# A change to a kernel

A Trainium2 kernel in raw Bass. Each change is traced through the code before it is run; then its result is given, and at the end why.

## The inputs

From the reference program:

~~~python
D_MODEL = 1024
BATCH = 1
SEQ = 512
DEPTH = 2
DEC_BATCH = 8
DEC_SEQ = 1
PAST_LEN = 4096
PAGE_SIZE = 128
ML_HEADS = 4
ML_DH = 128
ML_W = ML_HEADS * ML_DH
GLA_HEADS = 4
GLA_DK = 64
GLA_DV = 128
GLA_KW = GLA_HEADS * GLA_DK
GLA_VW = GLA_HEADS * GLA_DV
GLA_RANK = 16
GLA_TAU = 16.0
POOL_GROUPS = 4
POOL_GDIM = 128
POOL_W = POOL_GROUPS * POOL_GDIM
POOL_WINDOWS = (2, 4, 8, 16)
POOL_BUF = 15
N_BRANCH = 3
CHUNK = 64
D_FF = 2816
N_EXPERTS = 8
TOP_K = 2
D_FF_EXPERT = 1408
N_DENSE = (DEPTH + 1) // 2
N_MOE = DEPTH // 2
EPS = 1e-6
NEG = -1e30
IN_SPLITS = (ML_W, ML_W, ML_W, ML_HEADS, ML_HEADS, ML_W,
             GLA_KW, GLA_KW, GLA_VW, GLA_RANK, GLA_VW,
             POOL_W, N_BRANCH * D_MODEL)
D_IN = sum(IN_SPLITS)
kernel_name = 'hybrid_mlstm_gla_pool_decoder_step'
~~~

The reference program's inputs, by name, type and shape:

~~~text
x_prompt: float32 [1, 512, 1024]
x_sample: float32 [8, 1, 1024]
state_mlstm_C: float32 [2, 8, 4, 128, 128]
state_mlstm_n: float32 [2, 8, 4, 128]
state_mlstm_m: float32 [2, 8, 4]
state_gla_S: float32 [2, 8, 4, 64, 128]
state_pool_buf: float32 [2, 8, 15, 512]
norm1_g: float32 [2, 1024]
w_in: float32 [2, 1024, 7192]
mlstm_if_bias: float32 [2, 2, 4]
mlstm_norm_g: float32 [2, 512]
gla_gate_w: float32 [2, 16, 256]
gla_gate_b: float32 [2, 256]
gla_norm_g: float32 [2, 512]
pool_w: float32 [2, 4, 128, 128]
pool_scale: float32 [2, 512]
w_branch: float32 [2, 3, 512, 1024]
w_out: float32 [2, 1024, 1024]
norm2_g: float32 [2, 1024]
ffn_wg: float32 [1, 1024, 2816]
ffn_wu: float32 [1, 1024, 2816]
ffn_wd: float32 [1, 2816, 1024]
router_w: float32 [1, 1024, 8]
moe_wg: float32 [1, 8, 1024, 1408]
moe_wu: float32 [1, 8, 1024, 1408]
moe_wd: float32 [1, 8, 1408, 1024]
final_norm_g: float32 [1024]
~~~

## The kernel

This version passes the check below. Parts that the changes do not touch are left out, as marked.

~~~python
from contextlib import ExitStack
import numpy as np
import concourse.bass as bass
from concourse import mybir
F32 = mybir.dt.float32
F32R = mybir.dt.float32r
ALU = mybir.AluOpType
ACT = mybir.ActivationFunctionType
AX = mybir.AxisListType
P = 128
DEPTH = 2
D = 1024
KT = D // P
NP_TOK, NS_TOK = 512, 8
T = NP_TOK + NS_TOK
HALF = T // 2
TT = NP_TOK // P
H = 4
# ... lines 19 to 22 left out
E = 8
# ... lines 24 to 33 left out
Z_SMALL, Z_GK, Z_GQ, Z_GV, Z_Q, Z_K, Z_V, Z_PU, Z_MO = 0, 1, 3, 5, 9, 13, 17, 21, 25
# ... lines 35 to 42 left out
S_JOB = 3 * FE_TILES
# ... lines 44 to 49 left out
O_MIX = O_OUT + KT
O_DOWN = 2 * F_TILES
O_FFN = O_DOWN + KT
O_LAYER1 = O_MIX + O_FFN
# ... lines 54 to 62 left out
C_ID, C_ONE, C_NEG, C_KEEP, C_SEL, C_INV, C_IOTA = 0, 128, 256, 384, 512, 1024, 1088
# ... lines 64 to 67 left out
class Steps:
    def __init__(self, sem, **phases):
        self.sem, self.end, n = sem, {}, 0
        for name, k in phases.items():
            n += k
            self.end[name] = n
        self.total = n
    def after(self, name, rep=0):
        return rep * self.total + self.end[name]
# ... lines 77 to 80 left out
    before = sum(place(m) == place(n) for m in range(n + 1))
    a_turn = range(MOE0, MOE0 + S_JOB) if n >= MOE0 else range(FF_TURN)
    return 16 * before + j * (16 * sum(place(m) == place(n) for m in a_turn))
def turn(n):
# ... lines 85 to 95 left out
def decoder(nc, slabs, x_in, vectors, if_bias, gate_w, pool_w, consts, ml_m0, ml_n0, ml_C0,
            gla_S0, pool_in, pool_old, y_out, C_p, C_s, n_p, n_s, m_p, m_s, S_p, S_s, pool_u,
            pool_keep, gates_kept):
    ctx = ExitStack()
    def sb(name, shape, dt=F32, where=ctx):
        return where.enter_context(nc.sbuf_tensor(name, shape, dt))
    def sem(name):
# ... lines 103 to 108 stand in the diff
    raw = sb("raw", [P, RAW, KT, P])
    w_hi = sb("w_hi", [P, SPL, KT, P], F32R)
    w_lo = sb("w_lo", [P, SPL, KT, P], F32R)
    con = sb("con", [P, N_CONST])
    vec = sb("vec", [P, DEPTH, N_VEC])
    ifb = sb("ifb", [H, DEPTH, 2])
    sq = sb("sq", [P, 2, T])
    rs = sb("rs", [P, 2, T])
    ident = con[:, C_ID:C_ID + P]
    ones = con[:, C_ONE:C_ONE + P]
    neg_mask = con[:, C_NEG:C_NEG + P]
    keep_mask = con[:, C_KEEP:C_KEEP + P]
    select = con[0:H, C_SEL:C_SEL + H * P].rearrange("k (r c) -> k r c", c=P)
# ... lines 122 to 128 left out
    br = sb("br", [P, 12, T], where=mix)
    gla_in = ExitStack()
    gq = sb("gq", [P, 2, T], where=gla_in)
    gk = sb("gk", [P, 2, T], where=gla_in)
    gv = sb("gv", [P, H, T], where=gla_in)
# ... lines 134 to 148 left out
    w3 = sb("w3", [H, 3, NS_TOK], where=early)
    w3b = sb("w3b", [P, H, 3 * NS_TOK], where=early)
    w3t = sb("w3t", [NS_TOK, 3, H], where=early)
# ... lines 152 to 154 left out
    ea = sb("ea", [P, 2, NS_TOK], where=early)
    gla_mem, gla_a, gla_b, gla_c = ExitStack(), ExitStack(), ExitStack(), ExitStack()
    qz = sb("qz", [P, H, T], where=gla_mem)
# ... lines 158 to 161 left out
    S = sb("S", [P, 2, P], where=gla_a)
# ... lines 163 to 165 left out
    gla_i.close()
    dec = sb("dec", [P, 2, T], where=gla_b)
    gla_b.close()
# ... lines 169 to 180 stand in the diff
    kt = sb("kt", [P, TT, P], where=ml_mem)
    vt = sb("vt", [P, TT, P], where=ml_mem)
    wgt = sb("wgt", [P, TT, NP_TOK], where=ml_mem)
    dm = sb("dm", [P, TT, P], where=ml_mem)
    den = sb("den", [P, NP_TOK], where=ml_mem)
    den2 = sb("den2", [P, NP_TOK], where=ml_mem)
    vw = sb("vw", [P, TT, P], where=ml_mem)
    wcol = sb("wcol", [P, TT], where=ml_mem)
    C_t = sb("C_t", [P, H, P], where=ml_mem)
    n_row = sb("n_row", [1, H * P], where=ml_mem)
# ... lines 191 to 206 stand in the diff
    br_lo = sb("br_lo", [P, 12, T], F32R, where=late)
    mixed = sb("mixed", [P, KT, T], where=late)
    gs = sb("gs", [P, GATE_PLACES, T], where=late)
# ... lines 210 to 276 left out
    small_scaled, gate_scaled = sem("small_scaled"), sem("gate_scaled")
    gain_diag_ready, gain_row_ps, gain_row_ready = sem("gain_diag"), sem("gain_row_ps"), sem("gain_row")
    small_copied = sem("small_copied")
# ... lines 280 to 300 stand in the diff
        pool_phases[f"mm{gi}"] = 1
        pool_phases[f"y{gi}"] = 1
    po = Steps(sem("pool"), **pool_phases)
# ... lines 304 to 310 left out
    rt = Steps(sem("routing"), logits=1, turn=1, lt=2, cmp=2, tie=1, rank=1, sum=1, picks=3, mask=1,
               counted=1, pass1=1, pass2=1, pass3=1, ends=1, first=1, base=1, slot=1, prod=1, sumslot=1,
               index=1, past=1, expert=1, tables=3)
    wt = Steps(sem("shares"), norm=1, mx=1, sub=1, exp=1, tot=1, rtot=1, prob=1, mine=1, p2=1, two=1, rtwo=1,
# ... lines 315 to 333 left out
    def evac(o, j=0):
        return emptied[o % 2], j * FF_TILES + (o // 2 + 1)
# ... lines 336 to 342 left out
        at = N_GATES * l + k
# ... lines 344 to 381 left out
        return ((po.sem, po.after("y3", l)), (st_S, 16 * (l + 1)), (st_Ss, 32 * (l + 1)),
                (st_C, 16 * H * (l + 1)), (st_nm, 48 * (l + 1)), (st_Cs, 16 * H * (l + 1)),
                (st_ns, 16 * (l + 1)))
    @block.sync
    def _(sp):
        sp.dma_start(vec[:], vectors).then_inc(vectors_in, 16)
        def load(n):
# ... lines 389 to 392 left out
            if 0 <= i < N_GATES:
                sp.wait_ge(*evac(l * O_LAYER1 + Z_MO + i))
                sp.dma_start(gates_kept[l, i], sq[:, i % 2]).then_inc(gate_stored[i % 2], 16)
        turns_from = S_MIX + 2 * FF_REST
        for i in range(2):
            half = slice(i * KT // 2, (i + 1) * KT // 2)
            sp.dma_start(x[:, half], x_in[:, half]).then_inc(x_in_half[i], 16)
# ... lines 400 to 413 left out
        with sp.Fori(0, passes_sp) as j:
            own = sp.value_load(jt[:, bass.ds(j, 1)], min_val=0, max_val=(E - 1) * S_JOB)
            after = sp.value_load(jt[:, bass.ds(j + 1, 1)], min_val=0, max_val=(E - 1) * S_JOB)
            for i in range(RAW, S_JOB + RAW):
# ... lines 418 to 420 left out
                sp.dma_start(raw[:, place(n)],
                             slabs[bass.ds(first, 1)].rearrange("o p k c -> p (o k) c")).then_inc(
# ... lines 423 to 430 left out
    def _(pool):
        steps = [0]
        def step(ins):
            ins.then_inc(po.sem, 1)
            steps[0] += 1
            pool.wait_ge(po.sem, steps[0])
        def pool_average(l, gi):
            w, tt_op = WINDOWS[gi], nc.gpsimd.tensor_tensor
            src, shift = br[:, 8 + gi, 0:NP_TOK], 1
            for level in range(gi + 1):
                to = pa[:, level % 2]
# ... lines 442 to 444 left out
            if gi > 0:
                pool.wait_ge(po.sem, po.after(f"mm{gi - 1}", l))
# ... lines 447 to 449 left out
            half = w // 2
# ... lines 451 to 457 left out
            pool.wait_ge(po.sem, po.after(f"y{gi}", l))
        for l in range(DEPTH):
            if l > 0:
                pool.wait_ge(*evac(O_LAYER1 - 1))
                pool.wait_ge(*evac(O_LAYER1 - 2))
            else:
# ... lines 464 to 482 stand in the diff
            pool.wait_ge(pool_loaded, 32 * (l + 1))
            steps[0] = po.total * l
            step(nc.gpsimd.tensor_copy(ext[:, :, :, POOL_BUF], br[:, 8:12, NP_TOK:T]))
# ... lines 486 to 490 left out
            pool.dma_start(n_p[l], n_row[:]).then_inc(st_nm, 16)
            pool.dma_start(m_p[l], row_b[:, NP_TOK - 1:NP_TOK]).then_inc(st_nm, 16)
            pool.dma_start(m_s[l], m_new[:]).then_inc(st_nm, 16)
# ... lines 494 to 511 stand in the diff
                pool.wait_ge(s, n)
            for k in range(N_GATES):
                if k >= GATE_PLACES:
# ... lines 515 to 517 left out
                    else:
                        pool.wait_ge(*evac(l * O_LAYER1 + branch_out(before)))
# ... lines 520 to 522 left out
            if l == 0:
                for k in range(N_GATES - 2, N_GATES):
                    pool.wait_ge(*evac(branch_out(k)))
                nc.gpsimd.memset(zeros[:], 0.0).then_inc(zeros_ready, 1)
                pool.wait_ge(zeros_ready, 1)
                pool.dma_start(slots.rearrange("s d -> (s d)").rearrange("(p n c) -> p n c", p=P, c=ZEROS),
                               zeros[:].unsqueeze(1).to_broadcast([P, 25, ZEROS])).then_inc(
                                   slots_zeroed, 16)
                pool.wait_ge(slots_zeroed, 16)
        def load_rows(first):
            pool.dma_start(rows_in[:], slots[bass.ds(first, P)]).then_inc(rows_loaded, 16)
            for b in range(4):
                pool.dma_start(rest_in[REST * b:REST * (b + 1)],
                               slots[bass.ds(first + P, REST), D // 4 * b:D // 4 * (b + 1)]).then_inc(
# ... lines 537 to 550 left out
        def store_y(j):
            pool.wait_ge(y_main, j + 2)
            pool.dma_start(slots[bass.ds(j * CAP, P)], yt[:, 0]).then_inc(y_stored, 16)
            pool.wait_ge(y_added, j + 2)
            pool.dma_start(slots[bass.ds(j * CAP + P, REST)], yt[0:REST, 1]).then_inc(y_stored, 16)
# ... lines 556 to 579 left out
    def _(act):
        def split_hi(n, j=0):
            act.wait_ge(arrived[place(n)], arrivals(n, j))
            if n >= SPL:
                act.wait_ge(slab_done, j * turn(n) + (n - SPL + 1))
            nc.scalar.activation(w_hi[:, n % SPL], raw[:, place(n)], ACT.Copy).then_inc(hi_ready, 1)
# ... lines 586 to 602 left out
        def inputs(l, nb, ob):
            for i in range(Z_Q):
# ... lines 605 to 607 left out
                if i == 0:
# ... lines 609 to 612 left out
                    nc.scalar.activation(row_i[:], row_i[:], ACT.Identity,
                                         bias=ifb[:, l, 0:1]).then_inc(rows.sem, 1)
                    nc.scalar.activation(row_f[:], row_f[:], ACT.Identity,
                                         bias=ifb[:, l, 1:2]).then_inc(rows.sem, 1)
        def gla(l):
# ... lines 618 to 624 left out
            act.wait_ge(rows.sem, rows.after("abs", l))
            nc.scalar.activation(row_M[:], row_M[:], ACT.Exp, scale=-1.0).then_inc(rows.sem, 1)
# ... lines 627 to 629 left out
            act.wait_ge(rows.sem, rows.after("exp", l))
            nc.scalar.activation(row_M[:], row_M[:], ACT.Ln, bias=1.0).then_inc(rows.sem, 1)
# ... lines 632 to 637 left out
            nc.scalar.activation(ea[:], la[:, :, NP_TOK:T], ACT.Exp, scale=1.0 / 16).then_inc(g.sem, 1)
# ... lines 639 to 643 left out
                                 scale=-1.0 / 16).then_inc(g.sem, 1)
            fill(2)
            for tt in range(TT):
                act.wait_ge(g.sem, g.after("turn", l))
                nc.scalar.activation(gvt[:, tt], ps[:, 4 + tt], ACT.Copy).then_inc(g.sem, 1)
            fill(1)
            for tt in range(TT):
                act.wait_ge(g.sem, g.after("turnk", l))
                nc.scalar.activation(gkt[:, tt], ps[:, 4 + tt, 0:256], ACT.Copy).then_inc(g.sem, 1)
            fill(1)
            for tt in range(TT):
                rep = TT * l + tt
                fill(1)
                act.wait_ge(gc.sem, gc.after("o", rep))
                nc.scalar.activation(br[:, 4:8, token_tile(tt)],
                                     ps[:, 6, :].rearrange("p (h t) -> p h t", t=P),
                                     ACT.Copy).then_inc(gc.sem, 1)
                if tt == 2:
                    act.wait_ge(rows.sem, rows.after("m", l))
                    nc.scalar.activation(row_f[:, 0:NP_TOK], row_b[:, 0:NP_TOK], ACT.Exp,
                                         scale=-1.0).then_inc(rows.sem, 1)
# ... lines 665 to 667 left out
        def mlstm(l):
            act.wait_ge(rows.sem, rows.after("sdiff", l))
            nc.scalar.activation(w3[:], w3[:], ACT.Exp).then_inc(rows.sem, 1)
            fill(4)
            for h in range(H):
                rep = H * l + h
                at = lambda name: act.wait_ge(ml.sem, ml.after(name, rep))
                at("turn")
                nc.scalar.activation(kt[:], ps[:, 4].rearrange("p (a d) -> p a d", d=P),
                                     ACT.Copy).then_inc(ml.sem, 1)
# ... lines 678 to 687 left out
                nc.scalar.activation(C_t[:, h], ps[:, 5, 0:P], ACT.Copy).then_inc(ml.sem, 1)
                nc.scalar.activation(n_row[:, h * P:(h + 1) * P], ps[0:1, 5, P:2 * P],
                                     ACT.Copy).then_inc(ml.sem, 1)
                at("cst")
                nc.scalar.activation(den[:], ps[:, 7], ACT.Abs).then_inc(ml.sem, 1)
                fill(2)
                pool_out(l, h)
# ... lines 695 to 701 stand in the diff
            nc.scalar.activation(halves(br[:, 8 + gi]), ps[:, 4:6, 0:HALF], ACT.Copy,
                                 scale=vec[:, l, V_PS + gi:V_PS + gi + 1]).then_inc(po.sem, 1)
        def head_norm(l):
            act.wait_ge(ds.sem, ds.after("h", H * l + H - 1))
            for t in range(9):
                if t < 8:
# ... lines 708 to 710 left out
                    nc.scalar.activation(q[:, t % 2], br[:, t], ACT.Square).then_inc(hn_sq, 1)
# ... lines 712 to 727 left out
        def fill(k):
            for _ in range(k):
                i, half = divmod(fills[0], 2)
                fills[0] += 1
                if half or i >= N_FILL:
                    continue
                split_hi(fills[1] * LAYER1 + Z_Q + i + 2)
                if i > 0:
                    fill_out(fills[1], i - 1)
        def fill_out(l, i):
# ... lines 738 to 744 left out
            nc.scalar.activation(halves(sq[:, gate % 2]), out_ps(o), ACT.Copy).then_inc(emptied[o % 2], 1)
# ... lines 746 to 748 left out
        def gate_sigmoid(l, k):
            act.wait_ge(gate_scaled, N_GATES * l + k + 1)
            at = gate_back(l, k)[0]
            if H <= k < 2 * H:
                to = mixed[:, k - H]
            else:
                to = gs[:, at]
            nc.scalar.activation(to, gs[:, at], ACT.Sigmoid).then_inc(gate_sig, 1)
        def gates(l):
            for k in range(AHEAD):
                gate_sigmoid(l, k)
            for j in range(2 * H):
# ... lines 761 to 766 left out
                nc.scalar.activation(br_hi[:, j], br[:, j], ACT.Copy).then_inc(br_hi_ready, 1)
                gate_sigmoid(l, j + AHEAD)
        def merge(l, nb, ob):
            def mixed_high(mp):
                act.wait_ge(mix_steps, 16 * l + 4 * (mp + 1))
                for kk in (2 * mp, 2 * mp + 1):
                    nc.scalar.activation(mixed_hi[:, kk], mixed[:, kk], ACT.Copy).then_inc(
# ... lines 774 to 818 left out
        def turned(i, to, of, ready):
# ... lines 820 to 919 left out
    def _(dve):
        tt_op = nc.vector.tensor_tensor
        ts_op = nc.vector.tensor_scalar
        stt_op = nc.vector.scalar_tensor_tensor
        def split_lo(n, j=0):
            dve.wait_ge(hi_ready, j * turn(n) + (n + 1))
# ... lines 926 to 941 left out
        def inputs(l, nb, ob):
            for i in range(Z_Q):
# ... lines 944 to 947 left out
                if i == Z_SMALL:
# ... lines 949 to 954 left out
                    dve.wait_ge(*evac(o))
                    for n_rows, buf in ((H, row_i), (H, row_f), (16, glr)):
                        tt_op(buf[:], buf[:], rs[0:n_rows, 0], ALU.mult).then_inc(small_scaled, 1)
                for first, last, buf, at, scale in ((Z_GK, Z_GQ, gk, 0, None), (Z_GQ, Z_GV, gq, 0, DK ** -0.5),
                                                    (Z_GV, Z_Q, gv, 0, None)):
                    if first <= i < last:
                        to = halves(buf[:, at + i - first])
# ... lines 962 to 966 left out
        def gla(l):
# ... lines 968 to 992 left out
            for h in range(H):
                inc(stt_op(qz[:, h, 0:NP_TOK], gq[:, h // 2, 0:NP_TOK], head_half[:, h % 2:h % 2 + 1],
                           dec[:, h // 2, 0:NP_TOK], ALU.mult, ALU.mult))
                inc(ts_op(qz[:, h, NP_TOK:T], gq[:, h // 2, NP_TOK:T], head_half[:, h % 2:h % 2 + 1],
                          None, ALU.mult))
# ... lines 998 to 1004 stand in the diff
                at = lambda name: dve.wait_ge(gc.sem, gc.after(name, rep))
                inc = lambda ins: ins.then_inc(gc.sem, 1)
                at("att")
                inc(tt_op(att[:], ps[:, 4].rearrange("p (h t) -> p h t", t=P),
                          keep_mask.unsqueeze(1).to_broadcast([P, H, P]), ALU.mult))
                for j in range(2):
                    inc(ts_op(S_in[:, j], S[:, j], ge[:, 0, j, tt:tt + 1], None, ALU.mult))
# ... lines 1012 to 1020 left out
                for j in range(2):
                    inc(stt_op(S[:, j], S[:, j], ge[:, 2, j, tt:tt + 1], Ut[:, j], ALU.mult, ALU.add))
                (rows_sums, rows_maxima, rows_negated, rows_samples)[tt](l)
                fill(1)
        def gla_decode(l):
            for j in range(2):
# ... lines 1027 to 1053 stand in the diff
            ins.then_inc(rows.sem, 1)
        pr, sa = slice(0, NP_TOK), slice(NP_TOK, T)
        def rows_gates(l):
            at, inc = rows_at(l), rows_inc
            at("gates")
            inc(stt_op(row_M[:], row_f[:], -1.0, row_f[:], ALU.mult, ALU.max))
# ... lines 1060 to 1080 left out
        def rows_samples(l):
# ... lines 1082 to 1089 left out
            inc(tt_op(w3[:, 1], m_inter[:], m_new[:], ALU.subtract))
            inc(ts_op(w3[:, 2], m_new[:], -1.0, None, ALU.mult))
        def mlstm_columns(l):
            at, inc = rows_at(l), rows_inc
            fill(4)
            at("turn")
# ... lines 1096 to 1101 stand in the diff
                rep = H * l + h
                at = lambda name: dve.wait_ge(ml.sem, ml.after(name, rep))
                inc = lambda ins: ins.then_inc(ml.sem, 1)
                at("turn")
# ... lines 1106 to 1122 left out
                dve.wait_ge(ml.sem, ml.after("p23", rep))
# ... lines 1124 to 1126 left out
                inc(tt_op(den[:], den[:], ps[:, 4], ALU.max))
                at("maxd")
                inc(nc.vector.reciprocal(den2[:], den[:]))
                at("rec")
# ... lines 1131 to 1187 stand in the diff
                fills[0] += 1
                if half or i >= N_FILL:
                    continue
                split_lo(fills[1] * LAYER1 + Z_Q + i + 2)
                if 1 <= i < 1 + N_QKVU:
                    qkvu_out(fills[1], i - 1)
        def qkvu_out(l, i):
            o = l * O_LAYER1 + Z_Q + i
            out_done(l * LAYER1 + Z_Q + i)
            to, root = halves(qkvu(i)), halves(rs[:, 0])
# ... lines 1198 to 1208 left out
        def gates(l):
# ... lines 1210 to 1214 left out
            for t in range(2 * H, 3 * H):
                nc.vector.tensor_copy(br_hi[:, t], br[:, t]).then_inc(br_hi_ready, 1)
# ... lines 1217 to 1219 left out
            for k in range(2 * H):
                dve.wait_ge(hn_rs, 4 * l + k // 2 + 1)
                gain = vec[:, l, V_ML + k:V_ML + k + 1]
                stt_op(br[:, k], br[:, k], gain, mixed[:, k], ALU.mult, ALU.mult).then_inc(hn_n, 1)
                at = gate_back(l, k)[0]
                dve.wait_ge(hn_n, 3 * H * l + k + max(0, k - H) + 1)
                if k >= H:
                    tt_op(br[:, k], br[:, k], gs[:, at], ALU.mult).then_inc(hn_n, 1)
                    dve.wait_ge(hn_n, 3 * H * l + 2 * k - H + 2)
                dve.wait_ge(gate_sig, N_GATES * l + k + 1)
                tt_op(br[:, k], br[:, k], mixed[:, k - H] if k >= H else gs[:, at], ALU.mult).then_inc(gated, 1)
# ... lines 1231 to 1243 left out
        def branch_lo(l, t):
            dve.wait_ge(br_hi_ready, 12 * l + (t + H) % (3 * H) + 1)
            tt_op(br_lo[:, t], br[:, t], br_hi[:, t].bitcast(F32), ALU.subtract).then_inc(br_lo_ready, 1)
        def branch_outs(l, mp, s):
            n, ob = l * LAYER1 + S_BRANCH + 3 * mp + s, l * O_LAYER1
            for i in range(2):
# ... lines 1250 to 1260 left out
                to = gt[:] if s else mixed[:, 2 * mp + i]
                tt_op(halves(to), out_ps(o), halves(gs[:, at]), ALU.mult).then_inc(
                    emptied[o % 2], 1)
                if s > 0:
                    dve.wait_ge(*evac(o))
                    dve.wait_ge(*evac(ob + branch_out(2 * H + 6 * mp + i)))
# ... lines 1267 to 1346 left out
        def routing():
# ... lines 1348 to 1360 left out
            own = lt[:].unsqueeze(3).to_broadcast([P, 5, E, E])
# ... lines 1362 to 1568 left out
    def _(pe):
        mm = nc.tensor.matmul
        def exact(out, a, b, start=True, stop=True):
            return mm(out, a, b, start=start, stop=stop, skip_group_check=True)
# ... lines 1573 to 1580 left out
        def out_free(o, j=0):
            if o >= 2:
                pe.wait_ge(*evac(o - 2, j))
# ... lines 1584 to 1604 left out
        def gla(l, ob):
# ... lines 1606 to 1613 left out
            pe.wait_ge(*evac(ob + Z_Q - 1))
            pe.wait_ge(*evac(ob + Z_Q - 2))
            pe.wait_ge(g.sem, g.after("qk", l))
            for tt in range(TT):
                for h in range(H):
                    ins = nc.tensor.transpose(ps[:, 4 + tt, h * P:(h + 1) * P], gv[:, h, token_tile(tt)],
                                              ident)
# ... lines 1621 to 1626 stand in the diff
                                              ident)
                ins.then_inc(g.sem, 1)
            fill(1)
            pe.wait_ge(g.sem, g.after("copyk", l))
            for tt in range(TT):
                rep = TT * l + tt
                if tt > 0:
                    pe.wait_ge(gc.sem, gc.after("ns", rep - 1))
# ... lines 1635 to 1640 left out
                ins.then_inc(gc.sem, 1)
                fill(1)
                pe.wait_ge(gc.sem, gc.after("sin", rep))
                for h in range(H):
                    out = ps[:, 6, h * P:(h + 1) * P]
                    exact(out, gvt[:, tt, h * P:(h + 1) * P], att[:, h], True, False)
                    ins = exact(out, S_in[:, h // 2], qz[:, h, token_tile(tt)], False, True)
# ... lines 1648 to 1675 stand in the diff
            pe.wait_ge(rows.sem, rows.after("sexp", l))
            pe.wait_ge(dg.sem, dg.after("oc", 2 * l + 1))
            for tt in range(TT):
                nc.tensor.transpose(ps[:, 4, H * tt:H * tt + H], row_i[:, token_tile(tt)],
                                    ident[0:H, 0:H])
            for a in range(3):
# ... lines 1682 to 1693 stand in the diff
                if h > 0:
                    pe.wait_ge(po.sem, po.after(f"y{h - 1}", l))
                for tt in range(TT):
                    nc.tensor.transpose(ps[:, 4, tt * P:(tt + 1) * P], k[:, h, token_tile(tt)], ident)
                    nc.tensor.transpose(ps[:, 5, tt * P:(tt + 1) * P], v[:, h, token_tile(tt)], ident)
                exact(ps[:, 6], select[:, h], row_M[:, 0:NP_TOK]).then_inc(ml.sem, 1)
# ... lines 1700 to 1725 left out
                pe.wait_ge(ml.sem, ml.after("h", rep))
                pe.wait_ge(po.sem, po.after(f"w{h}", l))
                for hf in range(2):
                    ins = exact(ps[:, 4 + hf, 0:HALF], pw[:, h], pd[:, HALF * hf:HALF * (hf + 1)])
# ... lines 1730 to 1756 stand in the diff
                i = 8 * l + t
                pe.wait_ge(hn_sq, i + 1)
                if t >= 2:
                    pe.wait_ge(hn_ln, i - 1)
                for hf in range(2):
                    ins = exact(ps[:, 4 + 2 * (t % 2) + hf, 0:HALF], ones,
# ... lines 1763 to 1766 left out
        def fill(k):
            for _ in range(k):
                i, half = divmod(fills[0], 2)
                fills[0] += 1
                if i >= N_FILL:
                    continue
                n, o = fills[1] * LAYER1 + Z_Q + i, fills[1] * O_LAYER1 + Z_Q + i
                if not half:
                    slab_ready(n)
                    out_free(o)
                for kk in range(4 * half, 4 * half + 4):
                    ins = tile_product(out_ps(o), n % SPL, kk, h_hi, h_lo, kk, kk == 0, kk == KT - 1)
                if half:
                    ins.then_inc(slab_done, 1)
# ... lines 1781 to 1831 left out
        def turn_tile(i, of, turned):
# ... lines 1833 to 1836 left out
            ins.then_inc(turned, 1)
# ... lines 1838 to 1952 left out
def _slabs(a):
    out = []
    widths = (512, 512, 512, 4, 4, 512, 256, 256, 512, 16, 512, 512, 3072)
    mq, mk, mv, mi, mf, mo, gq, gk, gv, glr, go, pu, gates = np.cumsum((0,) + widths[:-1]).tolist()
    for l in range(DEPTH):
# ... lines 1958 to 1968 left out
        for m in range(0, D, 2 * P):
            half = {(n, c): _columns(wb[n], (c,))[0] for n in range(3) for c in (m, m + P)}
# ... lines 1971 to 2045 left out
        args.append(nc.dram_tensor(name, arrays[name].shape, F32, kind="ExternalInput").ap())
    for name, shape in outs.items():
        args.append(nc.dram_tensor(name, shape, F32, kind="ExternalOutput").ap())
# ... lines 2049 to 2062 left out
~~~

## The check

Each version is built for the chip and then run in the instruction-level simulator with its race detector on. The run must end, and the outputs must be finite and agree with the reference within bounds. A version can fail by a data race, a semaphore race, a deadlock, NaN or inf, wrong values, a read of memory that it has not written, or a refusal by the build. The simulator fills memory that was never written with NaN and refuses most reads of bytes that still belong to an earlier tile.

## Change 1, to the kernel above

~~~diff
--- before.py
+++ after.py
@@ -103,6 +103,9 @@
         return ctx.enter_context(nc.semaphore(name))
     ps = ctx.enter_context(nc.psum_tensor("ps", [P, 8, 512], F32))
     slots = nc.dram_tensor("token_slots", (SLOTS, D), F32).ap()
+    v_rows = nc.dram_tensor("gla_value_rows", (DEPTH, H, NS_TOK, P), F32).ap()
+    kq_rows = nc.dram_tensor("mlstm_key_query_rows", (DEPTH, 2, H, NS_TOK, P), F32).ap()
+    den_rows = nc.dram_tensor("mlstm_reciprocals", (DEPTH, 1, NS_TOK * H), F32).ap()
     x = sb("x", [P, KT, T])
     h_hi = sb("h_hi", [P, KT, T], F32R)
     h_lo = sb("h_lo", [P, KT, T], F32R)
@@ -169,12 +172,12 @@
     att = sb("att", [P, H, P], where=gla_c)
     S_in = sb("S_in", [P, 2, P], where=gla_c)
     Ut = sb("Ut", [P, 2, P], where=gla_c)
+    gv8 = sb("gv8", [NS_TOK, H, P], where=gla_c)
     gla_c.close()
     gla_a.close()
     gd = ExitStack()
-    Ss = sb("Ss", [P, NS_TOK, P], where=gd)
-    gdiag = sb("gdiag", [NS_TOK, 2, NS_TOK, P], where=gd)
-    gt8 = sb("gt8", [NS_TOK, 3, P], where=gd)
+    Ss = sb("Ss", [P, 2, NS_TOK, P], where=gd)
+    vb = sb("vb", [P, 2, NS_TOK, P], where=gd)
     gd.close()
     gla_mem.close()
     ml_mem = ExitStack()
@@ -191,16 +194,15 @@
     ml_mem.close()
     samp = ExitStack()
     Cs = sb("Cs", [P, 2, NS_TOK, P], where=samp)
-    Cq = sb("Cq", [P, NS_TOK, P], where=samp)
-    diag = sb("diag", [NS_TOK, 2, NS_TOK, P], where=samp)
-    tok8 = sb("tok8", [NS_TOK, 3, P], where=samp)
+    kb = sb("kb", [P, 2, NS_TOK, P], where=samp)
+    qb = sb("qb", [P, 2, NS_TOK, P], where=samp)
+    sb("end_of_n_row", [P, NS_TOK], where=samp)
     n_s0 = sb("n_s0", [NS_TOK, H, P], where=samp)
-    nq = sb("nq", [NS_TOK, P], where=samp)
-    n_tmp = sb("n_tmp", [NS_TOK, P], where=samp)
-    dcol = sb("dcol", [NS_TOK, 3], where=samp)
-    rdiag = sb("rdiag", [NS_TOK, NS_TOK], where=samp)
+    kq8 = sb("kq8", [NS_TOK, 2, H, P], where=samp)
+    den8 = sb("den8", [NS_TOK, 3, H], where=samp)
+    rec_b = sb("rec_b", [P, NS_TOK, H], where=samp)
     num8 = sb("num8", [P, NS_TOK], where=samp)
-    vs8 = sb("vs8", [P, NS_TOK], where=samp)
+    vs8 = sb("vs8", [P, H, NS_TOK], where=samp)
     samp.close()
     early.close()
     br_hi = sb("br_hi", [P, 12, T], F32R, where=late)
@@ -280,21 +282,22 @@
     act_scaled, gate_done = sem("act_scaled"), sem("gate_done")
     h_hi_ready, h_lo_ready = sem("h_hi_ready"), sem("h_lo_ready")
     ggw_in, m0_in, n0_in = sem("ggw_in"), sem("m0_in"), sem("n0_in")
-    S_in_s, C_in, pool_loaded = sem("S_in_s"), [sem("C_in0"), sem("C_in1")], sem("pool_loaded")
+    S_in_s, C_in, pool_loaded = [sem("S_in_s0"), sem("S_in_s1")], [sem("C_in0"), sem("C_in1")], sem("pool_loaded")
     st_S, st_C, st_nm, st_Cs, st_ns, st_Ss, st_pu, st_y, st_keep = (
         sem(n) for n in ("st_S", "st_C", "st_nm", "st_Cs", "st_ns", "st_Ss", "st_pu", "st_y", "st_keep"))
     g = Steps(sem("gla"), loga_pe=1, y=2, abs=2, exp=1, ln=1, loga=1, scan=8, diff=8, clip=1, e=5,
-              qk=11, turn=TT, copy=TT, turnk=TT, copyk=TT)
+              qk=11, turn=TT, copy=TT, turnk=TT, copyk=TT + 1)
     gc = Steps(sem("gla_chunk"), att=1, mask=1, sin=2, o=1, ocopy=1, su=4, ns=2)
-    dg = Steps(sem("gla_decode"), turn=1, copy=1, diag=2, decay=1, add=1, o=1, oc=1)
+    dg = Steps(sem("gla_decode"), scaled=2, add=1, o=1, oc=1)
     rows = Steps(sem("rows"), gates=2, abs=2, exp=1, ln=1, logf=1, b=1, a=1, M=1, m=2, enm=1,
-                 inter=1, smax=1, sdiff=3, sexp=1, turn=1, turned=3)
+                 inter=1, smax=1, sdiff=3, sexp=1, turn=1, turned=4)
     ml = Steps(sem("mlstm"), turn=1, copies=2, dm=1, exps=7, scol=1, sc01=1, p01=2, sc23=1, p23=2,
                vw=1, out=1, cst=2, absd=1, maxd=1, rec=1, h=1)
-    ds = Steps(sem("mlstm_decode"), vs=1, turn=1, copy=1, diag=2, carry=1, nt=1, n=1, nq=1, den=1,
-               dabs=1, dmax=1, drec=1, rd=1, add=1, cq=1, num=1, h=1)
-    outer_done, gla_outer_done = sem("outer_done"), sem("gla_outer_done")
-    reciprocals_spread = sem("reciprocals_spread")
+    sn = Steps(sem("sample_norm"), vs=1, nt=1, n=1, nsum=1, nq=1, den=1, dabs=1, dmax=1, drec=1)
+    ds = Steps(sem("mlstm_decode"), scaled=2, add=1, cq=1, num=1, h=1)
+    v_rows_stored, vb_in = sem("v_rows_stored"), [sem("vb_in0"), sem("vb_in1")]
+    kq_rows_stored, den_stored, rec_in = sem("kq_rows_stored"), sem("den_stored"), sem("rec_in")
+    kb_in, qb_in = [sem("kb_in0"), sem("kb_in1")], [sem("qb_in0"), sem("qb_in1")]
     pool_phases = {"ext": 1}
     for gi in range(4):
         pool_phases[f"w{gi}"] = 3 * (gi + 1) + 5
@@ -464,19 +467,25 @@
                 pool.dma_start(pool_keep, pool_old).then_inc(st_keep, 16)
             pool.dma_start(m_s0[:], ml_m0[l]).then_inc(m0_in, 16)
             pool.dma_start(ggw[:], gate_w[l]).then_inc(ggw_in, 16)
+            pool.wait_ge(g.sem, g.after("copyk", l))
+            pool.dma_start(v_rows[l].rearrange("h b e -> b h e"), gv8[:]).then_inc(v_rows_stored, 16)
+            pool.wait_ge(v_rows_stored, 16 * (l + 1))
             pool.wait_ge(gc.sem, gc.after("ns", TT * l + TT - 1))
+            for j in range(2):
+                pool.dma_start(Ss[:, j], gla_S0[l, j]).then_inc(S_in_s[j], 16)
+                for half in range(2):
+                    own = v_rows[l, 2 * j + half].rearrange("b e -> (b e)").unsqueeze(0)
+                    pool.dma_start(vb[64 * half:64 * half + 64, j].rearrange("p b e -> p (b e)"),
+                                   own.to_broadcast([64, NS_TOK * P])).then_inc(vb_in[j], 16)
             pool.dma_start(S_p[l], S[:]).then_inc(st_S, 16)
             for j in range(2):
-                i = 2 * l + j
-                if j == 0:
-                    pool.wait_ge(st_S, 16 * (l + 1))
-                else:
-                    pool.wait_ge(st_Ss, 16 * i)
-                pool.dma_start(Ss[:], gla_S0[l, j]).then_inc(S_in_s, 16)
-                pool.wait_ge(dg.sem, dg.after("oc", i))
-                pool.dma_start(S_s[l, j], Ss[:]).then_inc(st_Ss, 16)
+                pool.wait_ge(dg.sem, dg.after("oc", 2 * l + j))
+                pool.dma_start(S_s[l, j], Ss[:, j]).then_inc(st_Ss, 16)
+            pool.dma_start(n_s0[:], ml_n0[l]).then_inc(n0_in, 16)
             pool.dma_start(pw[:], pool_w[l]).then_inc(pool_loaded, 16)
             pool.dma_start(ext[:, :, :, 0:POOL_BUF], pool_in[l]).then_inc(pool_loaded, 16)
+            pool.wait_ge(rows.sem, rows.after("turned", l))
+            pool.dma_start(kq_rows[l].rearrange("a h b e -> b a h e"), kq8[:]).then_inc(kq_rows_stored, 16)
             for i in range(2):
                 pool.wait_ge(*evac(l * O_LAYER1 + Z_MO - 1 - i))
             pool.dma_start(pool_u[l], br[:, 8:12, NP_TOK - POOL_BUF:T]).then_inc(st_pu, 16)
@@ -494,18 +503,30 @@
             pool.wait_ge(ml.sem, ml.after("h", H * l + H - 1))
             pool.wait_ge(st_C, 16 * H * (l + 1))
             pool.wait_ge(st_nm, 48 * (l + 1))
-            pool.dma_start(n_s0[:], ml_n0[l]).then_inc(n0_in, 16)
+            pool.wait_ge(kq_rows_stored, 16 * (l + 1))
+            def across(to, a, h, landed):
+                own = kq_rows[l, a, h].rearrange("b e -> (b e)").unsqueeze(0)
+                pool.dma_start(to[:, h % 2].rearrange("p b e -> p (b e)"),
+                               own.to_broadcast([P, NS_TOK * P])).then_inc(landed[h % 2], 16)
+            for h in range(2):
+                pool.dma_start(Cs[:, h], ml_C0[l, h]).then_inc(C_in[h], 16)
+                across(kb, 0, h, kb_in)
+                across(qb, 1, h, qb_in)
+            pool.wait_ge(sn.sem, sn.after("drec", l))
+            pool.dma_start(den_rows[l, 0].rearrange("(b h) -> b h", h=H), den8[:, 2]).then_inc(den_stored, 16)
+            pool.wait_ge(den_stored, 16 * (l + 1))
+            pool.dma_start(rec_b[:].rearrange("p b h -> p (b h)"),
+                           den_rows[l].to_broadcast([P, NS_TOK * H])).then_inc(rec_in, 16)
+            pool.dma_start(n_s[l], n_s0[:]).then_inc(st_ns, 16)
             for h in range(H):
                 i = H * l + h
-                if h == 0:
-                    pool.dma_start(Cs[:, 0], ml_C0[l, 0]).then_inc(C_in[0], 16)
-                if h > 0:
-                    pool.wait_ge(st_Cs, 16 * i)
-                if h + 1 < H:
-                    pool.dma_start(Cs[:, (h + 1) % 2], ml_C0[l, h + 1]).then_inc(C_in[(h + 1) % 2], 16)
                 pool.wait_ge(ds.sem, ds.after("h", i))
                 pool.dma_start(C_s[l, h], Cs[:, h % 2]).then_inc(st_Cs, 16)
-            pool.dma_start(n_s[l], n_s0[:]).then_inc(st_ns, 16)
+                if h + 2 < H:
+                    across(kb, 0, h + 2, kb_in)
+                    across(qb, 1, h + 2, qb_in)
+                    pool.wait_ge(st_Cs, 16 * (i + 1))
+                    pool.dma_start(Cs[:, h % 2], ml_C0[l, h + 2]).then_inc(C_in[h % 2], 16)
             pool.wait_ge(st_Cs, 16 * H * (l + 1))
             pool.wait_ge(st_ns, 16 * (l + 1))
             for s, n in mixers_done(l):
@@ -695,7 +716,7 @@
                 fill(1)
             fill(2)
             for h in range(H):
-                fill(5)
+                fill(4)
         def pool_out(l, gi):
             act.wait_ge(po.sem, po.after(f"mm{gi}", l))
             act.wait_ge(st_pu, 16 * (l + 1))
@@ -998,7 +1019,10 @@
             inc(tt_op(gk[:, :, 0:NP_TOK], gk[:, :, 0:NP_TOK], la[:, :, 0:NP_TOK], ALU.mult))
             inc(tt_op(ge[:, 2], ge[:, 0], ge[:, 1], ALU.mult))
             inc(nc.vector.memset(S[:], 0.0))
-            fill(4)
+            fill(2)
+            at("turnk")
+            inc(nc.vector.tensor_copy(gv8[:], ps[0:NS_TOK, 4:8, 256:256 + P]))
+            fill(2)
             at("copyk")
             for tt in range(TT):
                 rep = TT * l + tt
@@ -1027,27 +1051,20 @@
                 rep = 2 * l + j
                 at = lambda name: dve.wait_ge(dg.sem, dg.after(name, rep))
                 inc = lambda ins: ins.then_inc(dg.sem, 1)
-                at("turn")
-                inc(nc.vector.tensor_copy(gt8[:], ps[0:NS_TOK, 4, 0:3 * P].rearrange(
-                    "b (a d) -> b a d", d=P)))
-                at("copy")
-                for half in range(2):
-                    spread(inc, gdiag[:, half], gt8[:, 1 + half])
-                fill(2)
-                dve.wait_ge(S_in_s, 16 * (rep + 1))
-                inc(tt_op(Ss[:], Ss[:], ea[:, j].unsqueeze(2).to_broadcast([P, NS_TOK, P]), ALU.mult))
-                at("decay")
-                dve.wait_ge(gla_outer_done, rep + 1)
-                inc(tt_op(Ss[:].rearrange("p (a b) d -> p a (b d)", a=2), Ss[:].rearrange("p (a b) d -> p a (b d)", a=2),
-                          ps[:, 4:6], ALU.add))
-                fill(2)
+                if j > 0:
+                    dve.wait_ge(dg.sem, dg.after("oc", rep - 1))
+                dve.wait_ge(S_in_s[j], 16 * (l + 1))
+                inc(by_token(Ss[:, j], ea[:, j]))
+                dve.wait_ge(vb_in[j], 32 * (l + 1))
+                inc(by_token(vb[:, j], gk[:, j, NP_TOK:T]))
+                at("scaled")
+                inc(tt_op(Ss[:, j], Ss[:, j], vb[:, j], ALU.add))
+                fill(4)
                 at("o")
                 inc(nc.vector.tensor_copy(br[:, 4 + 2 * j:6 + 2 * j, NP_TOK:T],
                                           ps[:, 6, 0:16].rearrange("p (b h) -> p h b", h=2)))
-        def spread(inc, to, rows8):
-            inc(tt_op(to, rows8.unsqueeze(1).to_broadcast([NS_TOK, NS_TOK, P]),
-                      ident[0:NS_TOK, 0:NS_TOK].unsqueeze(2).to_broadcast([NS_TOK, NS_TOK, P]),
-                      ALU.mult))
+        def by_token(state, factors):
+            return tt_op(state, state, factors.unsqueeze(2).to_broadcast([P, NS_TOK, P]), ALU.mult)
         def rows_at(l):
             return lambda name, more=0: dve.wait_ge(rows.sem, rows.after(name, l) + more)
         def rows_inc(ins):
@@ -1096,6 +1113,7 @@
             inc(nc.vector.tensor_copy(acol[:], ps[:, 4, 0:16].rearrange("p (a h) -> p a h", h=H)))
             inc(nc.vector.tensor_copy(w3t[:], ps[0:NS_TOK, 4, 32:44].rearrange("p (a h) -> p a h", h=H)))
             inc(nc.vector.tensor_copy(w3b[:], ps[:, 5, 0:96].rearrange("p (h w) -> p h w", h=H)))
+            inc(nc.vector.tensor_copy(kq8[:].rearrange("b a h e -> b a (h e)"), ps[0:NS_TOK, 6:8]))
             at("turned")
         def mlstm(l):
             for h in range(H):
@@ -1131,57 +1149,58 @@
                 inc(tt_op(br[:, h, 0:NP_TOK], ps[:, 6], den2[:], ALU.mult))
                 fill(3)
                 at("h")
+        def sample_norms(l):
+            at = lambda name: dve.wait_ge(sn.sem, sn.after(name, l))
+            inc = lambda ins: ins.then_inc(sn.sem, 1)
+            keys, queries = kq8[:, 0], kq8[:, 1]
+            over_heads = lambda w: w.unsqueeze(2).to_broadcast([NS_TOK, H, P])
+            inc(tt_op(vs8[:], v[:, :, NP_TOK:T], w3b[:, :, 0:NS_TOK], ALU.mult))
+            dve.wait_ge(kq_rows_stored, 16 * (l + 1))
+            inc(tt_op(keys, keys, over_heads(w3t[:, 0]), ALU.mult))
+            dve.wait_ge(n0_in, 16 * (l + 1))
+            at("nt")
+            inc(tt_op(n_s0[:], n_s0[:], over_heads(w3t[:, 1]), ALU.mult))
+            at("n")
+            inc(tt_op(n_s0[:], n_s0[:], keys, ALU.add))
+            at("nsum")
+            inc(tt_op(queries, queries, n_s0[:], ALU.mult))
+            at("nq")
+            inc(nc.vector.tensor_reduce(den8[:, 0], queries, AX.X, ALU.add))
+            at("den")
+            inc(stt_op(den8[:, 1], den8[:, 0], -1.0, den8[:, 0], ALU.mult, ALU.max))
+            at("dabs")
+            inc(tt_op(den8[:, 1], den8[:, 1], w3t[:, 2], ALU.max))
+            at("dmax")
+            inc(nc.vector.reciprocal(den8[:, 2], den8[:, 1]))
         def mlstm_decode(l):
             fill(2)
             dve.wait_ge(st_C, 16 * H * (l + 1))
             dve.wait_ge(st_nm, 48 * (l + 1))
-            for i in range(2):
-                dve.wait_ge(*evac(l * O_LAYER1 + Z_PU - 1 - i))
+            sample_norms(l)
             for h in range(H):
-                rep, C_h = H * l + h, Cs[:, h % 2]
+                rep, b = H * l + h, h % 2
+                C_h = Cs[:, b]
                 at = lambda name: dve.wait_ge(ds.sem, ds.after(name, rep))
                 inc = lambda ins: ins.then_inc(ds.sem, 1)
                 if h > 0:
                     dve.wait_ge(ds.sem, ds.after("h", rep - 1))
-                inc(tt_op(vs8[:], v[:, h, NP_TOK:T], w3b[:, h, 0:NS_TOK], ALU.mult))
-                at("turn")
-                inc(nc.vector.tensor_copy(tok8[:], ps[0:NS_TOK, 4, 0:3 * P].rearrange(
-                    "b (a d) -> b a d", d=P)))
-                at("copy")
-                for a in range(2):
-                    spread(inc, diag[:, a], tok8[:, 1 + a])
+                dve.wait_ge(C_in[b], 16 * (rep // 2 + 1))
+                inc(by_token(C_h, w3b[:, h, NS_TOK:2 * NS_TOK]))
+                dve.wait_ge(kb_in[b], 16 * (rep // 2 + 1))
+                inc(by_token(kb[:, b], vs8[:, h]))
                 fill(2)
-                dve.wait_ge(C_in[h % 2], 16 * (rep // 2 + 1))
-                inc(tt_op(C_h, C_h, w3b[:, h, NS_TOK:2 * NS_TOK].unsqueeze(2).to_broadcast(
-                    [P, NS_TOK, P]), ALU.mult))
-                inc(ts_op(n_tmp[:], tok8[:, 1], w3t[:, 0, h:h + 1], None, ALU.mult))
-                at("nt")
-                dve.wait_ge(n0_in, 16 * (l + 1))
-                inc(stt_op(n_s0[:, h], n_s0[:, h], w3t[:, 1, h:h + 1], n_tmp[:], ALU.mult, ALU.add))
-                at("n")
-                inc(tt_op(nq[:], n_s0[:, h], tok8[:, 2], ALU.mult))
-                at("nq")
-                inc(nc.vector.tensor_reduce(dcol[:, 0:1], nq[:], AX.X, ALU.add))
-                at("den")
-                inc(stt_op(dcol[:, 1:2], dcol[:, 0:1], -1.0, dcol[:, 0:1], ALU.mult, ALU.max))
-                at("dabs")
-                inc(ts_op(dcol[:, 1:2], dcol[:, 1:2], w3t[:, 2, h:h + 1], None, ALU.max))
-                at("dmax")
-                inc(nc.vector.reciprocal(dcol[:, 2:3], dcol[:, 1:2]))
-                at("drec")
-                inc(ts_op(rdiag[:], ident[0:NS_TOK, 0:NS_TOK], dcol[:, 2:3], None, ALU.mult))
-                dve.wait_ge(outer_done, rep + 1)
-                C2 = C_h.rearrange("p (a b) d -> p a (b d)", a=2)
-                inc(tt_op(C2, C2, ps[:, 4:6], ALU.add))
+                at("scaled")
+                inc(tt_op(C_h, C_h, kb[:, b], ALU.add))
                 at("add")
-                inc(tt_op(Cq[:].rearrange("p (a b) d -> p a (b d)", a=2), C2, ps[:, 6:8], ALU.mult))
+                dve.wait_ge(qb_in[b], 16 * (rep // 2 + 1))
+                inc(tt_op(qb[:, b], qb[:, b], C_h, ALU.mult))
                 fill(2)
                 at("cq")
-                inc(nc.vector.tensor_reduce(num8[:], Cq[:], AX.X, ALU.add))
+                inc(nc.vector.tensor_reduce(num8[:], qb[:, b], AX.X, ALU.add))
                 at("num")
-                dve.wait_ge(reciprocals_spread, rep + 1)
-                inc(tt_op(br[:, h, NP_TOK:T], num8[:], ps[:, 4, 0:NS_TOK], ALU.mult))
-                fill(1)
+                if h == 0:
+                    dve.wait_ge(rec_in, 16 * (l + 1))
+                inc(tt_op(br[:, h, NP_TOK:T], num8[:], rec_b[:, :, h], ALU.mult))
         def fill(k):
             for _ in range(k):
                 i, half = divmod(fills[0], 2)
@@ -1621,6 +1640,8 @@
                 ins.then_inc(g.sem, 1)
             fill(1)
             pe.wait_ge(g.sem, g.after("copy", l))
+            for h in range(H):
+                nc.tensor.transpose(ps[0:NS_TOK, 4 + h, 256:256 + P], gv[:, h, NP_TOK:T], ident)
             for tt in range(TT):
                 for j in range(2):
                     ins = nc.tensor.transpose(ps[:, 4 + tt, j * P:(j + 1) * P], gk[:, j, token_tile(tt)],
@@ -1648,28 +1669,14 @@
                 ins.then_inc(gc.sem, 1)
                 fill(1)
         def gla_decode(l):
-            pe.wait_ge(gc.sem, gc.after("ns", TT * l + TT - 1))
             for j in range(2):
                 rep = 2 * l + j
+                fill(4)
                 if j > 0:
                     pe.wait_ge(dg.sem, dg.after("oc", rep - 1))
-                sa = slice(NP_TOK, T)
-                nc.tensor.transpose(ps[0:NS_TOK, 4, 0:P], gk[:, j, sa], ident)
-                nc.tensor.transpose(ps[0:NS_TOK, 4, P:2 * P], gv[:, 2 * j, sa], ident)
-                nc.tensor.transpose(ps[0:NS_TOK, 4, 2 * P:3 * P], gv[:, 2 * j + 1, sa],
-                                    ident).then_inc(dg.sem, 1)
-                fill(2)
-                pe.wait_ge(dg.sem, dg.after("diag", rep))
-                for half in range(2):
-                    for c in range(2):
-                        ins = exact(ps[64 * half:64 * half + 64, 4 + c],
-                                    gt8[:, 0, 64 * half:64 * half + 64],
-                                    gdiag[:, half, 4 * c:4 * c + 4])
-                ins.then_inc(gla_outer_done, 1)
-                fill(2)
                 pe.wait_ge(dg.sem, dg.after("add", rep))
                 for b in range(NS_TOK):
-                    ins = exact(ps[:, 6, 2 * b:2 * b + 2], Ss[:, b], qz[:, 2 * j:2 * j + 2, NP_TOK + b])
+                    ins = exact(ps[:, 6, 2 * b:2 * b + 2], Ss[:, j, b], qz[:, 2 * j:2 * j + 2, NP_TOK + b])
                 ins.then_inc(dg.sem, 1)
         def mlstm(l):
             fill(4)
@@ -1682,12 +1689,16 @@
                 nc.tensor.transpose(ps[0:NS_TOK, 4, 32 + H * a:32 + H * a + H], w3[:, a],
                                     ident[0:H, 0:H])
             for h in range(H):
-                ins = exact(ps[:, 5, 24 * h:24 * h + 24], select[:, h], w3[:].rearrange("h a b -> h (a b)"))
+                exact(ps[:, 5, 24 * h:24 * h + 24], select[:, h], w3[:].rearrange("h a b -> h (a b)"))
+            for i in range(2):
+                pe.wait_ge(*evac(l * O_LAYER1 + Z_PU - 1 - i))
+            for a, rows_of in enumerate((k, q)):
+                for h in range(H):
+                    ins = nc.tensor.transpose(ps[0:NS_TOK, 6 + a, h * P:(h + 1) * P],
+                                              rows_of[:, h, NP_TOK:T], ident)
             ins.then_inc(rows.sem, 1)
             pe.wait_ge(rows.sem, rows.after("turned", l))
             pe.wait_ge(st_Ss, 32 * (l + 1))
-            for i in range(2):
-                pe.wait_ge(*evac(l * O_LAYER1 + Z_PU - 1 - i))
             for h in range(H):
                 rep = H * l + h
                 at = lambda name: pe.wait_ge(ml.sem, ml.after(name, rep))
@@ -1730,27 +1741,7 @@
                 ins.then_inc(po.sem, 1)
                 fill(1)
         def mlstm_decode(l):
-            fill(2)
-            pe.wait_ge(po.sem, po.after("y3", l))
-            for h in range(H):
-                rep = H * l + h
-                at = lambda name: pe.wait_ge(ds.sem, ds.after(name, rep))
-                at("vs")
-                nc.tensor.transpose(ps[0:NS_TOK, 4, 0:P], vs8[:], ident)
-                nc.tensor.transpose(ps[0:NS_TOK, 4, P:2 * P], k[:, h, NP_TOK:T], ident)
-                nc.tensor.transpose(ps[0:NS_TOK, 4, 2 * P:3 * P], q[:, h, NP_TOK:T],
-                                    ident).then_inc(ds.sem, 1)
-                fill(2)
-                at("diag")
-                for c in range(2):
-                    exact(ps[:, 4 + c], tok8[:, 0], diag[:, 0, 4 * c:4 * c + 4])
-                for c in range(2):
-                    ins = exact(ps[:, 6 + c], ones[0:NS_TOK], diag[:, 1, 4 * c:4 * c + 4])
-                ins.then_inc(outer_done, 1)
-                fill(2)
-                at("add")
-                exact(ps[:, 4, 0:NS_TOK], ones[0:NS_TOK], rdiag[:]).then_inc(reciprocals_spread, 1)
-                fill(1)
+            fill(2 + 4 * H)
         def head_norm(l):
             pe.wait_ge(po.sem, po.after("y3", l))
             for t in range(8):
~~~

### Trace

**1. The hunks.**
- DRAM scratch: `v_rows`, `kq_rows`, `den_rows`.
- `gla_c` gains `gv8`. `gd` becomes `Ss` and `vb`, each [P,2,8,128].
- `samp` becomes `Cs`, `kb`, `qb`, a pad, `n_s0`, `kq8`, `den8`, `rec_b`, `num8`, `vs8`.
- Semaphores: `S_in_s` is split in two. `copyk` is 5, `turned` is 4, `dg` and `ds` shrink, `sn` is new.
- Pool: rows are spread by DRAM round trips. `Ss` loads precede the `S_p` store. `n_s0` loads early.
- ACT: `fill(5)` becomes `fill(4)`.
- DVE: `gv8` and `kq8` copies, `by_token`, `sample_norms`.
- PE: transposes of sample rows into banks 4-7 (columns 256:384) and banks 6-7. The outer products are gone.

**2. DRAM scratch.** `v_rows` is written from `gv8`, and `pool.wait_ge(v_rows_stored, 16 * (l + 1))` precedes the broadcast reads. `kq_rows` waits `kq_rows_stored`, and `den_rows` waits `den_stored`. Each is indexed by layer. The Trainium skill (DMA: Bandwidth & Descriptors) orders DMAs only by the completion semaphore, and these waits supply it. Closed.

**3. `gv8` and `copyk`.** PE waits "copy", writes four [8,128] transposes, then the `gk` transposes to columns 0:256. The fourth `turnk` increment follows all of them. DVE waits `at("turnk")` and copies. ACT makes 4 increments and DVE 1, which is `copyk=TT + 1`. PE waits for all five before it reuses bank 4. Data and counts hold. ACT reads `ps[:, 4 + tt, 0:256]` and DVE reads `ps[0:NS_TOK, 4:8, 256:256 + P]` after the same wait, however. Both touch quadrant 0 of banks 4-7, with nothing between them. The PSUM page of the Trainium skill counts read against read on one bank and quadrant as a collision. That exposure remains open.

**4. `gd` placement.** `gla_c` and `gla_a` are closed before `gd` opens, so `gd` starts where `gla_a` started. Let G be the bytes of `gla_mem` after `qz`, and s the offset of `S` inside `gla_a`. `Ss` is at 0..8192 of `gd` and `vb` at 8192..16384. Question: is `S` under them? Lines 158-161 are left out, so s is not printed.

The removed code gives a bound. It had `Ss` at 0..4096, `gdiag` to 12288 and `gt8` to 13824. DVE wrote `gdiag` and `gt8` without any wait on `st_S`, so `S` was not beneath those. The load of `Ss` did carry `pool.wait_ge(st_S, 16 * (l + 1))`. That fits `S` lying under `Ss`, as it would if it headed `gla_a`. The alternative is s at or above 13824.

**5. New Pool order.** After `gc` "ns", Pool issues `pool.dma_start(Ss[:, j], gla_S0[l, j])` and the `vb` loads for both j, and only then `pool.dma_start(S_p[l], S[:])`. No wait lies between. With s in 0..3072, `Ss[:, 0]` at 0..4096 lands on `S` while or before `S_p` reads it. With s from 13824 up to below 16384, the `vb` load lands on it. Only s at or above 16384 escapes this pair.

**6. The escaping layout against `n_s0`.** `gla_mem` closes directly before `ml_mem`, and `samp` starts at the same base. `n_s0` is at 3·8192 + 32 = 24608 and ends at 26656. `n_row` ends at 20512 + 2048 + 2048 = 24608, so the pad clears it. `S` would be at 8320 + G + s, at least 24704. To clear `n_s0` it must start at 26656 or later.

If the four hidden lines are the known GLA buffers `la` (4160), `gvt` (8192), `gkt` (4096) and `ge` (96), then `S` starts at 8320 + 16544 = 24864. That is inside `n_s0`.

Pool issues `S_p`, waits only `dg` "oc" twice, and issues `pool.dma_start(n_s0[:], ml_n0[l])`. Nothing waits `st_S` there, and `oc` says nothing about the `S_p` read. So this layout races as well, on partitions 0-7. `Ss` ends at 16512 + G; for G above 8096 the unfinished `S_s` reads meet the `n_s0` load too. Hidden buffers with other sizes could avoid all three.

**7. `vb` over other memory.** `att`, `S_in`, `Ut`, `gvt` and `gkt` are last read before "ns", which Pool has waited for. `gv8` is covered by `v_rows_stored`. `gv8`, at 4096 of the `gla_c` area, may touch the tail of `dec` (4160 bytes), but its DVE write waits "turnk", after every `qk` read. Closed.

**8. GLA decode counts.** `S_in_s[j]` reaches 16 then 32. `vb_in[j]` gets two DMAs per layer, 32 then 64. DVE makes two increments for "scaled" and one for "add"; PE makes "o" and DVE "oc". PE lost its wait on `gc` "ns", but its bank 6 write waits "add". "add" follows the load, which Pool issued after "ns", and "ns" includes `ocopy`. Partitions 0-63 receive head 2j and 64-127 head 2j+1, as before. Fills are still 4 per j. Neither PE's `fill(4)` nor DVE's "add" waits on the other in a cycle.

**9. `kq8`.** PE waits `dg` "oc" and then the two `evac` waits, which used to stand after "turned". DVE has no fill between "turned" and the first `ml` "turn", so those evacuations were already due before this point. No deadlock. PE fills banks 6-7, DVE makes the fourth "turned" increment, and PE waits for it before it writes bank 6. `keys` is scaled only after `kq_rows_stored`. Closed.

**10. `sample_norms`.** There are nine increments for nine phases, each dependent step behind an `at`. `n_s0` waits `n0_in`. `den8` is stored after "drec", and `n_s` after that. `n_s0` itself lies past `n_row`, so it clears `ml_mem`. `vs8` is complete before "nt" passes. Closed.

**11. mLSTM decode loop.** `C_in[b]`, `kb_in[b]` and `qb_in[b]` need 16 at h=0, 32 at h=2, and 48 at layer 1, h=0. Pool issues exactly those. `kb` and `qb` reload after "h", after their last reads, and `Cs` waits `st_Cs`. The product has value dimension on partitions and key on the free axis, as the old matmul gave. `rec_b[:, :, h]` matches the (b h) layout. PE's `head_norm` finds no decode read of PSUM. Closed.

**12. Space.** `samp` grows from about 25.2 KB to about 31.1 KB, but the full total cannot be formed from the printed lines.

**13. Weighing.** The arithmetic and counts hold. The main fault is the lost `st_S` ordering: `S` is still being read by DMA while `Ss`, `vb` or `n_s0` is loaded over it. The layouts that fit the old code and the known buffers give an overlap. The ACT and DVE reads of one bank add to the same class. The hidden allocation lines leave some doubt. The forecast is a data race, first in layer 0 at the `Ss` load beside the `S_p` store.

Verdict before the run: it fails with a data race (chance of passing: 30 in 100).

### Result

The version failed with a data race.

~~~text
PsumBankConflict: PSUM bank conflict (core 0): Activation READ(ps) and the earlier DVE READ(ps) both use PSUM bank 4, partitions 0-31, and nothing orders them: the earlier instruction is DVE instruction #82 and engine Activation is only synchronized with DVE instructions through #81.
Prior Instruction I-3942 : DVE TensorCopy wait:S[gla]>=53 out=[dt.float32@gv8_set:[[512, 8], [1, 512]]] in=[dt.float32@ps_set+2304:[[4096, 8], [512, 4], [1, 128]]]  update:S[gla]++1
Current Instruction I-1945 : ACT Activation wait:S[gla]>=53 out=[dt.float32@gkt_set:[[1024, 128], [1, 256]]] in=[dt.float32@ps_set+2048:[[4096, 128], [1, 256]], 0, 1, 0] func=ActivationFunctionType.Copy  update:S[gla]++1
~~~

## Trying a fix

Step 3 found it: DVE instruction #82 is the `gv8` copy, and both copies wait only `S[gla]>=53`, the end of `turnk`, before reading bank 4. A phase between them orders the pair. Steps 5 and 6 left likely store overlaps; those are ordered too.

~~~diff
--- before.py
+++ after.py
@@ -287,5 +287,5 @@
         sem(n) for n in ("st_S", "st_C", "st_nm", "st_Cs", "st_ns", "st_Ss", "st_pu", "st_y", "st_keep"))
     g = Steps(sem("gla"), loga_pe=1, y=2, abs=2, exp=1, ln=1, loga=1, scan=8, diff=8, clip=1, e=5,
-              qk=11, turn=TT, copy=TT, turnk=TT, copyk=TT + 1)
+              qk=11, turn=TT, copy=TT, turnk=TT, rows8=1, copyk=TT)
     gc = Steps(sem("gla_chunk"), att=1, mask=1, sin=2, o=1, ocopy=1, su=4, ns=2)
     dg = Steps(sem("gla_decode"), scaled=2, add=1, o=1, oc=1)
@@ -472,4 +472,6 @@
             pool.wait_ge(v_rows_stored, 16 * (l + 1))
             pool.wait_ge(gc.sem, gc.after("ns", TT * l + TT - 1))
+            pool.dma_start(S_p[l], S[:]).then_inc(st_S, 16)
+            pool.wait_ge(st_S, 16 * (l + 1))
             for j in range(2):
                 pool.dma_start(Ss[:, j], gla_S0[l, j]).then_inc(S_in_s[j], 16)
@@ -478,8 +480,8 @@
                     pool.dma_start(vb[64 * half:64 * half + 64, j].rearrange("p b e -> p (b e)"),
                                    own.to_broadcast([64, NS_TOK * P])).then_inc(vb_in[j], 16)
-            pool.dma_start(S_p[l], S[:]).then_inc(st_S, 16)
             for j in range(2):
                 pool.wait_ge(dg.sem, dg.after("oc", 2 * l + j))
                 pool.dma_start(S_s[l, j], Ss[:, j]).then_inc(st_Ss, 16)
+            pool.wait_ge(st_Ss, 32 * (l + 1))
             pool.dma_start(n_s0[:], ml_n0[l]).then_inc(n0_in, 16)
             pool.dma_start(pw[:], pool_w[l]).then_inc(pool_loaded, 16)
@@ -670,5 +672,5 @@
             fill(1)
             for tt in range(TT):
-                act.wait_ge(g.sem, g.after("turnk", l))
+                act.wait_ge(g.sem, g.after("rows8", l))
                 nc.scalar.activation(gkt[:, tt], ps[:, 4 + tt, 0:256], ACT.Copy).then_inc(g.sem, 1)
             fill(1)
@@ -1683,4 +1685,5 @@
             pe.wait_ge(rows.sem, rows.after("sexp", l))
             pe.wait_ge(dg.sem, dg.after("oc", 2 * l + 1))
+            pe.wait_ge(st_Ss, 32 * (l + 1))
             for tt in range(TT):
                 nc.tensor.transpose(ps[:, 4, H * tt:H * tt + H], row_i[:, token_tile(tt)],
@@ -1699,5 +1702,4 @@
             ins.then_inc(rows.sem, 1)
             pe.wait_ge(rows.sem, rows.after("turned", l))
-            pe.wait_ge(st_Ss, 32 * (l + 1))
             for h in range(H):
                 rep = H * l + h
~~~

ACT now waits for 54, which only the DVE copy supplies, and `copyk` still ends at 58. The failed run shows DVE reaching that copy before ACT's first `gkt` copy, so no cycle is expected. `S` is stored before any load over it, and `n_s0` and `kq8` follow the `S_s` stores, which need only `oc`. The hidden allocations and anything later that the stopped run never reached remain the risk, but the traced counts support a pass. Chance of passing: 77 in 100.

The patched version passed the check.

The pass confirms that the `rows8` phase cures the pair on bank 4; the patched version was not run on a chip. The moved `S_p` store and the `st_S` and `st_Ss` waits rest on guesses at left-out allocation lines. No run tested them alone, so the patch may add more order than needed. It gives up the `Ss` and `vb` loads ahead of that store, and the overlap of ACT's and DVE's copies.

## Why change 1 failed

The deciding rule stands in the PSUM page of the Trainium skill: two engines on one bank and quadrant must be ordered, reads included, whichever bytes they touch. Before the change only ACT read these banks at this point.

A chip would be harmed where the reads overlap in time: the skill measured a `PSUM_COLLISION` error and mostly wrong data for ScalarE-read with VectorE-read. This kernel was not run on a chip.

The trace in hindsight. The outcome was right, but the cause ranked first was not the one reported. Step 3 found the reported pair and left it open.

Step 13 is false in "first in layer 0 at the `Ss` load beside the `S_p` store": the run stopped earlier, at the copies released by "turnk", before any chunk.

Steps 4 to 6 built their overlaps on unprinted allocations. The failed run never reached those DMAs, and the patched version orders them, so its pass does not show whether `S` lay under `Ss`, `vb` or `n_s0`. Step 6's "this layout races as well" holds only if its guess at the hidden buffers does.

Step 9 says "Closed" too early. It does not place `kq8` against `Ss`, and in change 1 nothing ordered the `S_s` stores before DVE's copy into `kq8`. Whether the two buffers overlap rests on the same left-out lines.

To carry over. When a change lets a second engine read a PSUM bank that another engine already reads, whichever columns each one takes, check that a semaphore orders the two reads per bank and quadrant, and rank that certain pair above overlaps that rest on unprinted allocations.
